# A change to a kernel

A Trainium2 kernel in raw Bass. Each change is traced through the code before it is run; then its result is given, and at the end why.

## The inputs

From the reference program:

~~~python
D_MODEL = 1024
BATCH = 1
SEQ = 256
DEPTH = 1
CHUNK = 64
PLE_DIM = 256
HEAD_DIM = 64
SWA_HEADS = 8
SWA_KV_HEADS = 2
SWA_GROUP = SWA_HEADS // SWA_KV_HEADS
WINDOW = 128
SWA_BLOCK = WINDOW
FOX_HEADS = 8
FOX_BLOCK = 128
D_FF = 4 * D_MODEL
N_BRANCH = 2
RMS_EPS = 1e-6
SWA_Q = SWA_HEADS * HEAD_DIM
SWA_KV = SWA_KV_HEADS * HEAD_DIM
FOX_W = FOX_HEADS * HEAD_DIM
GATE_W = N_BRANCH * D_MODEL
SPLIT_POINTS = tuple(np.cumsum([SWA_Q, SWA_KV, SWA_KV, FOX_W, FOX_W, FOX_W, FOX_HEADS]).tolist())
D_IN = SPLIT_POINTS[-1] + GATE_W
N_HEADS_A = 8
HEAD_DIM_A = 64
ROT_DIM = HEAD_DIM_A // 4
ROPE_THETA = 500000.0
N_HEADS_IDX = 8
HEAD_DIM_IDX = 64
TOPK_MAX = 256
Q_BLOCK = 128
N_HEADS_R = 4
HEAD_DIM_RK = 128
HEAD_DIM_RV = 256
RET_CHUNK = 128
RET_THETA = 10000.0
D_FF_2 = 2816
NORM_EPS = 1e-6
NEG = -1e30
D_IN_2 = sum(SPLIT_SIZES)
_drawn_inputs = setup_inputs
def setup_inputs(seed=0):
    out = dict(first_inputs(seed))
    for name, value in second_inputs(seed + 1).items():
        if name != "x":
            out[name + "_2"] = value
    return out
def setup_inputs(seed=0):
    import zlib
    import numpy as np
    out = dict(_drawn_inputs(seed))
    spreads = {}
    factors = {'g_mix': 6.805,
     'swa_sinks': 8.0,
     'g_mlp': 3.138,
     'g_ple': 132.809,
     'g_final': 2.716,
     'b_ada_2': 4.975,
     'norm1_w_2': 8.0,
     'gn_w_2': 8.0,
     'norm2_w_2': 8.0,
     'final_norm_w_2': 24.104}
    for name, (base, spread) in spreads.items():
        noise = np.random.default_rng([zlib.crc32(name.encode()), seed]).standard_normal(out[name].shape)
        drawn = base * np.exp(spread * noise) if base else spread * noise
        out[name] = __import__('jax').numpy.asarray(drawn.astype(out[name].dtype))
    for name, factor in factors.items():
        out[name] = (out[name] * factor).astype(out[name].dtype)
    return out
~~~

## The kernel

This version passes the check below. Parts that the changes do not touch are left out, as marked.

~~~python
from contextlib import ExitStack
import numpy as np
import concourse.bass as bass
from concourse import mybir
P = 128
F32 = mybir.dt.float32
F32R = mybir.dt.float32r
BF16 = mybir.dt.bfloat16
ALU = mybir.AluOpType
ACT = mybir.ActivationFunctionType
AX = mybir.AxisListType
SEQ = 256
TILES = SEQ // P
D = 1024
KT = D // P
HD = 64
HEADS = 8
# ... lines 18 to 31 left out
AHEAD = 3
# ... lines 33 to 35 left out
V_GMIX, V_GMLP, V_GPLE, V_NORM1, V_NORM2, V_GN, V_BADA, V_C = 0, 8, 16, 24, 32, 40, 48, 96
# ... lines 37 to 57 left out
    for dim, theta, c0, s0 in ((16, 500000.0, C_COS_A, C_SIN_A), (R_DK, 10000.0, C_COS_R, C_SIN_R)):
# ... lines 59 to 76 left out
        self.count = [0] * RAW
    def add(self, loads, slot=None):
# ... lines 79 to 90 left out
def build(nc, x, p, g_mix, w_in, b_forget, swa_sinks, w_br_swa, w_br_fox, w_mix_out, g_mlp, w_ff1, w_ff2,
# ... lines 92 to 105 left out
    U_BR = len(st.slot)
    for w in (w_br_swa[0], w_br_fox[0]):
        for half in range(2):
            for kp in range(2):
                st.add([(0, 512, pair(w, kp, 512 * half, 512))])
    U_MO = len(st.slot)
    for half, kp in SQUARE:
# ... lines 113 to 123 left out
    U_FFE = len(st.slot)
    for kk in range(4):
        st.add([(0, 512, wide(ff2, 4 * (FF_CHUNKS - 1) + kk))])
    U_PP = len(st.slot)
    for kk in range(2):
        st.add([(0, 512, wide(w_ple_proj[0], kk))])
    U_PG = len(st.slot)
    for half, kp in SQUARE:
        st.add([(0, 512, pair(w_ple_gate[0], kp, 512 * half, 512))])
    U_IN2 = len(st.slot)
# ... lines 134 to 138 left out
    for half in range(2):
# ... lines 140 to 142 left out
    for half in range(2):
# ... lines 144 to 146 left out
    for half, kp in SQUARE:
# ... lines 148 to 167 left out
    with ExitStack() as ctx:
        def sb(name, shape, dt=F32):
            return ctx.enter_context(nc.sbuf_tensor(name, shape, dt))
        sems = {}
        def sem(name):
            if name not in sems:
                sems[name] = ctx.enter_context(nc.semaphore(name))
            return sems[name]
        raw = sb("raw", [P, RAW, 2, 512])
        w_hi = sb("w_hi", [P, SPLIT, 2, 512], F32R)
        w_lo = sb("w_lo", [P, SPLIT, 2, 512], F32R)
        xT_hi = sb("xT_hi", [P, KT, SEQ], F32R)
        xT_lo = sb("xT_lo", [P, KT, SEQ], F32R)
        sT_hi = sb("sT_hi", [P, KT, SEQ], F32R)
        sT_lo = sb("sT_lo", [P, KT, SEQ], F32R)
        h = sb("h", [P, TILES, D])
        nat = sb("nat", [P, 2, TILES, 512])
        junk = sb("junk", [P, 512], BF16)
        cst = sb("cst", [P, C_COLS])
        zero_r = sb("zero_r", [P, P], F32R)
        identr = sb("identr", [P, P], F32R)
        slope_id = sb("slope_id", [P, HEADS, P], F32R)
        rstd_id = sb("rstd_id", [P, TILES, P])
        swa_dist = sb("swa_dist", [P, KEYS], F32R)
# ... lines 192 to 203 stand in the diff
        at = [0]
        def sm(n):
            at[0] += n
            assert at[0] <= 640
# ... lines 208 to 223 left out
        lf = sm(16).rearrange("p (t n) -> p t n", t=2)
# ... lines 225 to 227 left out
        ada_col = sm(32)
        iw = sm(16).rearrange("p (t n) -> p t n", t=2)
        top8 = sm(16).rearrange("p (t n) -> p t n", t=2)
        gate_a1 = sm(8)
        gate_a2 = sm(8)
# ... lines 233 to 237 left out
        def z(c0, *dims):
            n = int(np.prod(dims))
            assert c0 + n <= Z.shape[1]
            v = Z[:, c0:c0 + n]
            if len(dims) == 2:
                v = v.rearrange("p (a b) -> p a b", a=dims[0])
            if len(dims) == 3:
                v = v.rearrange("p (a b c) -> p a b c", a=dims[0], b=dims[1])
            return v
# ... lines 247 to 254 left out
        gates = z(6400, TILES, 2, D)
        ada_acc = z(0, 6 * D)
        ada_raw = z(6 * D, 4, 1536)
        p_sb = z(6 * D + 6144, TILES, SEQ)
# ... lines 259 to 265 stand in the diff
        work = z(3200, KEYS)
        decay = z(1536, R_HEADS, KEYS)
        qsT = z(3584, 4, SEQ)
        ksT = z(4608, 4, SEQ)
# ... lines 270 to 272 left out
        vr = z(8704, TILES, D)
        gr = z(10752, TILES, D)
        gates2 = {(0, 0): z(3584, TILES, 512), (0, 1): z(4608, TILES, 512), (1, 0): z(5632, TILES, 512), (1, 1): z(12800, TILES, 512)}
        temp = z(13824, 3, 512)
        grow2 = z(10752, D)
# ... lines 278 to 280 left out
        B = ctx.enter_context(nc.psum_tensor("B", [P, 8, 512], F32))
        landed = [sem(f"landed{i}") for i in range(RAW)]
        hi_done, lo_done, units_used = sem("hi_done"), sem("lo_done"), sem("units_used")
# ... lines 284 to 287 left out
        def _(sp):
# ... lines 289 to 311 left out
            for u in range(U_FFE, U_FNL):
# ... lines 313 to 330 left out
                    sp.wait_ge(sem("y_ready"), TILES + 2 * t + half + 1)
                    sp.dma_start(out[0, t * P:(t + 1) * P, 512 * half:512 * half + 512],
                                 h[:, t, 512 * half:512 * half + 512]).then_inc(sem("stored"), 16)
# ... lines 334 to 339 stand in the diff
            roots = [0]
            def root(k, n=1, t0=0, t1=TILES):
                roots[0] += 1
# ... lines 343 to 353 left out
            root(1)
            with pool.Fori(1, KT) as kt:
                for q in range(4):
# ... lines 357 to 368 stand in the diff
            pool.dma_start(decay.rearrange("p r n -> p (r n)"), decay_dram).then_inc(sem("decay_in"), 16)
            for i in range(R_HEADS):
                pool.wait_ge(sem("gvar"), i + 1)
# ... lines 372 to 378 left out
        def _(act):
            done = [0]
            def split_hi(u, n, landed_at, used_at):
                act.wait_ge(landed[st.slot[u]], landed_at)
                if used_at is not None:
                    act.wait_ge(units_used, used_at)
                nc.scalar.activation(w_hi[:, u % SPLIT, :, 0:n], raw[:, st.slot[u], :, 0:n], ACT.Copy).then_inc(hi_done, 1)
            def split_to(u_last):
                for u in range(done[0], u_last + 1):
                    split_hi(u, spans(u), st.landed[u], u - SPLIT + 1 if u >= SPLIT else None)
                done[0] = max(done[0], u_last + 1)
            wt = [0]
            def wide_hi(banks, dst, kt0, scale=None, bias=None):
                for i, b in enumerate(banks):
                    act.wait_ge(sem("wt_done"), wt[0] + 1)
                    for kk in range(2):
                        kt = kt0 + 2 * i + kk
# ... lines 396 to 424 left out
            def head_pt(n):
# ... lines 426 to 428 left out
                nc.scalar.activation(probT[:, n % 2, :], B[:, 6, 0:KEYS], ACT.Copy).then_inc(sem("pt_copied"), 1)
            def head_out_hi(m, kt):
                act.wait_ge(sem("pv_done"), 2 * m + 2)
                nc.scalar.activation(sT_hi[:, kt, :], B[:, 7, (m % 2) * SEQ:(m % 2 + 1) * SEQ], ACT.Copy).then_inc(sem("aT_hi"), 1)
# ... lines 433 to 436 left out
            act.dma_start(vrows[V_BADA:V_BADA + 48, :], b_ada_2.rearrange("(k p) -> k p", p=P)).then_inc(sem("vectors_in"), 16)
            act.dma_start(vrows[V_C:V_C + 8, :], c_2[0].rearrange("(k p) -> k p", p=P)).then_inc(sem("vectors_in"), 16)
            act.wait_ge(sem("vec_T"), 1)
            nc.scalar.activation(vec[:, :], B[:, 7, 0:V_ROWS], ACT.Copy).then_inc(sem("vec_done"), 1)
# ... lines 441 to 449 left out
            act.wait_ge(units_used, 4)
# ... lines 451 to 457 left out
            last.then_inc(sem("evac"), 1)
            for c in range(1, 5):
                split_to(4 * c + 3 + AHEAD)
                act.wait_ge(units_used, 4 * c + 4)
                if 2 <= c < 4:
                    act.wait_ge(sem("natT_bank"), 2 * c - 3)
                for t in range(TILES):
                    bank = B[:, 2 * (c % 2) + t, :]
# ... lines 466 to 470 left out
                last.then_inc(sem("evac"), 1)
# ... lines 472 to 478 left out
                if c == 3:
                    act.wait_ge(sem("cum_done"), 1)
                    nc.scalar.activation(cum[:, 0, :], B[0:HEADS, 7, 0:SEQ], ACT.Copy)
                    nc.scalar.activation(cum[:, 2, :], B[0:HEADS, 7, 0:SEQ], ACT.Copy, scale=-1.0).then_inc(sem("cum_hi"), 1)
            for n in range(2 * HEADS + 4):
                u = 20 + n
                split_to(u + AHEAD)
                if n < 16 and n % 4 == 3:
                    c = 5 + n // 4
                    act.wait_ge(units_used, u + 1)
# ... lines 489 to 492 left out
                    last.then_inc(sem("evac"), 1)
# ... lines 494 to 510 left out
            nc.scalar.activation(ctmp, vec[:, V_C:V_C + 8], ACT.Tanh, scale=0.5).then_inc(sem("c_tanh"), 1)
# ... lines 512 to 519 left out
            def hidden_hi():
                for i, b in enumerate((2, 3)):
                    nc.scalar.activation(xT_hi[:, 2 * i:2 * i + 2, :], B[:, b, :].rearrange("p (k n) -> p k n", k=2),
                                         ACT.Copy).then_inc(sem("hid_hi"), 1)
            split_to(U_FF + 3 + AHEAD)
            act.wait_ge(sem("rstd_done"), 2)
            act.wait_ge(units_used, U_FF + 4)
            relu2(2)
            with act.Fori(1, FF_CHUNKS) as j:
                act.wait_ge(sem("hid_T"), j * 2)
                hidden_hi()
                def loop_split(r):
                    u = U_FFL + r
                    act.wait_ge(landed[st.slot[u]], j * 16 + (st.landed[u] - 16))
                    act.wait_ge(units_used, j * 8 + (u - SPLIT - 7))
                    nc.scalar.activation(w_hi[:, u % SPLIT, :, :], raw[:, st.slot[u], :, :], ACT.Copy).then_inc(hi_done, 1)
                for r in range(AHEAD, 7):
                    loop_split(r)
                act.wait_ge(units_used, j * 8 + (U_FFL - 4))
                relu2(j * 2 + 2)
                for r in range(7, 8 + AHEAD):
                    loop_split(r)
            done[0] = U_FFE + AHEAD
            act.wait_ge(sem("hid_T"), 2 * FF_CHUNKS)
            hidden_hi()
# ... lines 545 to 559 stand in the diff
                                         scale=half_rstd[:, 1, t:t + 1]).then_inc(sem("pg_exp"), 1)
                if half == 0:
                    act.wait_ge(sem("hg_done"), 2)
                    squares(3, 0)
                    squares(4, 0, pg)
            act.wait_ge(sem("h_done"), 12)
# ... lines 566 to 571 stand in the diff
                                     scale=0.5).then_inc(sem("gate_b"), 1)
                if i == 1:
                    act.wait_ge(sem("mod_1"), 1)
                    wide_hi((2, 3), xT_hi, 0, gate_a1, ada_col[:, 0:8])
            wide_hi((4, 5), xT_hi, 4, gate_a1, ada_col[:, 0:8])
            act.wait_ge(sem("y_ready"), TILES)
            for q in range(60):
                u = U_IN2 + q
                split_to(u + AHEAD)
                c = q // 4
                if q % 4 == 3:
                    act.wait_ge(units_used, u + 1)
                    if c in (2, 3, 5, 6):
                        act.wait_ge(sem("natT_bank"), {2: 9, 3: 10, 5: 12, 6: 14}[c])
                    for t in range(TILES):
                        bank = B[:, 2 * (c % 2) + t, :]
                        if c == 1:
                            for dup in range(2):
                                to_nat(1, t, bank[:, 0:HD], 1.0, nat[:, 1, t, dup * HD:(dup + 1) * HD])
                            last = to_nat(1, t, bank[:, HD:HD + 8], HEADS ** -0.5, iw[:, t, :])
                        elif c in (0, 2, 3, 5, 6):
                            last = to_nat((0, 1, 0, 1, 0, 0, 1)[c], t, bank, {0: HD ** -0.5, 2: -HD ** -0.5}.get(c, 1.0))
                        elif c == 4:
                            last = to_nat(0, t, bank, 1.0, vs[:, t, :])
# ... lines 596 to 603 left out
                    last.then_inc(sem("evac"), 1)
# ... lines 605 to 637 left out
            act.wait_ge(sem("mod_2"), 1)
            wide_hi((2, 3), xT_hi, 0, gate_a2, ada_col[:, 16:24])
            wide_hi((4, 5), xT_hi, 4, gate_a2, ada_col[:, 16:24])
            def ffn_hi(par, count):
                act.wait_ge(sem("ffn_T"), count)
                nc.scalar.activation(sT_hi[:, 2 * par:2 * par + 2, :], B[:, 2 + par, :].rearrange("p (k n) -> p k n", k=2),
                                     ACT.Copy).then_inc(sem("ffn_hi"), 1)
# ... lines 645 to 648 left out
            act.wait_ge(units_used, U_FN + 4)
            ffn_tanh(0)
            with act.Fori(0, (FN_CHUNKS - 1) // 2) as i:
                def ffn_split(q):
# ... lines 653 to 655 left out
                    act.wait_ge(units_used, i * 12 + (u - SPLIT + 1))
                    nc.scalar.activation(w_hi[:, u % SPLIT, :, :], raw[:, st.slot[u], :, :], ACT.Copy).then_inc(hi_done, 1)
                for half in range(2):
# ... lines 659 to 661 left out
                    act.wait_ge(units_used, i * 12 + (U_FNL + 6 * half + 4))
# ... lines 663 to 677 left out
        def _(dve):
            done = [0]
            chain = [0]
            def link(ins):
                chain[0] += 1
                ins.then_inc(sem("dve_chain"), 1)
                dve.wait_ge(sem("dve_chain"), chain[0])
            def split_to(u_last):
                for u in range(done[0], u_last + 1):
                    dve.wait_ge(hi_done, u + 1)
                    n = spans(u)
                    nc.vector.tensor_tensor(w_lo[:, u % SPLIT, :, 0:n], raw[:, st.slot[u], :, 0:n],
                                            w_hi[:, u % SPLIT, :, 0:n].bitcast(F32), ALU.subtract).then_inc(lo_done, 1)
                done[0] = max(done[0], u_last + 1)
# ... lines 692 to 706 left out
            def mean_square(k, count, link_it=False):
                dve.wait_ge(sem("squares"), count)
                return nc.vector.scalar_tensor_tensor(ms[:, k, :], sq[:, k, 0, :], EPS, sq[:, k, 1, :], ALU.add, ALU.add)
            def copy_T(k, dst, banks, n):
                for i, b in enumerate(banks):
# ... lines 712 to 716 left out
            def head_min(n, swa):
                dve.wait_ge(sem("scores_done"), n + 1)
                for t, (k0, k1) in enumerate(TILE_KEYS):
                    last = nc.vector.tensor_reduce(rmin[:, n, t:t + 1], B[:, 4 + n % 2, k0:k1], AX.X, ALU.min)
                if swa:
                    link(last)
                    last = nc.vector.tensor_scalar(rmin[:, n, :], rmin[:, n, :], nsink[:, n:n + 1], None, ALU.min)
                last.then_inc(sem("rmin_done"), 1)
            def head_norm(n, swa):
                dve.wait_ge(sem("exp_done"), n + 1)
                if swa:
                    link(nc.vector.tensor_tensor(psum_e[:, n, :], psum_e[:, n, :], esink[:, n, :], ALU.add))
                link(nc.vector.reciprocal(rden[:, n, :], psum_e[:, n, :]))
                for t, (k0, k1) in enumerate(TILE_KEYS):
                    last = nc.vector.tensor_scalar(prob[:, n % 2, k0:k1], prob[:, n % 2, k0:k1], rden[:, n, t:t + 1], None, ALU.mult)
                last.then_inc(sem("probs_done"), 1)
            def head_out_lo(m, kt):
                dve.wait_ge(sem("aT_hi"), m + 1)
# ... lines 735 to 741 stand in the diff
            wide_lo((2, 3), xT_hi, xT_lo, 4, V_GMIX)
            split_to(1)
            mean_square(0, 4).then_inc(sem("ms_done"), 1)
            dve.wait_ge(sem("rstd_done"), 1)
            nc.vector.tensor_scalar(half_rstd[:, 0, :], rstd[:, 0, :], 0.5, None, ALU.mult).then_inc(sem("half_done"), 1)
            nc.vector.tensor_scalar(nr8, rstd[:, 0, :], -HD ** -0.5, None, ALU.mult).then_inc(sem("nr8_done"), 1)
# ... lines 748 to 753 left out
            for i in range(HEADS):
                nc.vector.tensor_scalar(slope_id[:, i, :], ident, 2.0 ** -(i + 1), None, ALU.mult)
                last = nc.vector.tensor_copy(pick[:, i, :], cst[0:HEADS, C_IDENT + i:C_IDENT + i + 1].to_broadcast([HEADS, P]))
            last.then_inc(sem("tables"), 1)
            dve.wait_ge(sem("sinks_in"), 16)
            nc.vector.tensor_scalar(nsink, sink, -1.0, None, ALU.mult).then_inc(sem("nsink"), 1)
            dve.wait_ge(sem("nsink"), 1)
            split_to(AHEAD + 3)
            dve.wait_ge(sem("forget_in"), 16)
            dve.wait_ge(sem("evac"), 1)
# ... lines 764 to 766 left out
            split_to(7 + AHEAD)
            copy_T(0, kaT, (4,), 2)
            dve.wait_ge(sem("f_act"), 3)
            nc.vector.scalar_tensor_tensor(lf, fz, 0.0, fa, ALU.min, ALU.subtract).then_inc(sem("log_f"), 1)
            for k, dst in ((1, qaT), (2, qbT), (3, kbT)):
                split_to(4 * k + 7 + AHEAD)
                copy_T(k, dst, (4, 5), 2)
                if k == 2:
                    dve.wait_ge(sem("cum_hi"), 1)
                    link(nc.vector.tensor_tensor(cum[:, 1, :], B[0:HEADS, 7, 0:SEQ], cum[:, 0, :].bitcast(F32), ALU.subtract))
                    nc.vector.tensor_scalar(cum[:, 3, :], cum[:, 1, :].bitcast(F32), -1.0, None, ALU.mult).then_inc(sem("cum_lo"), 1)
            for n in range(2 * HEADS + 4):
                split_to(20 + n + AHEAD)
                if n < 16:
                    head_min(n, n < HEADS)
                if 0 <= n - 1 < 16:
# ... lines 783 to 807 stand in the diff
            split_to(U_MO + 5 + AHEAD)
            dve.wait_ge(units_used, U_MO + 6)
            for t in range(TILES):
                add_h(t, 0, 4 + t, 0.5)
            split_to(U_MO + 6 + AHEAD)
            wide_lo((2, 3), sT_hi, sT_lo, 0, V_GMLP)
            split_to(U_MO + 7 + AHEAD)
            dve.wait_ge(units_used, U_MO + 8)
# ... lines 816 to 819 left out
            link(nc.vector.tensor_scalar(ctmp, ctmp, 0.5, 0.5, ALU.mult, ALU.add))
            link(nc.vector.tensor_tensor(silu_c, ctmp, vec[:, V_C:V_C + 8], ALU.mult))
            split_to(U_FF + 1 + AHEAD)
            wide_lo((4, 5), sT_hi, sT_lo, 4, V_GMLP)
            split_to(U_FF + 3 + AHEAD)
            for q in range(4):
                dve.wait_ge(sem(f"ada_in{q}"), 16)
                nc.vector.tensor_scalar(ada_acc[:, 1536 * q:1536 * (q + 1)], ada_raw[:, q, :], silu_c[:, 0:1], None,
                                        ALU.mult).then_inc(sem("ada_used"), 1)
            def hidden_lo():
                for i, b in enumerate((2, 3)):
                    nc.vector.tensor_tensor(xT_lo[:, 2 * i:2 * i + 2, :], B[:, b, :].rearrange("p (k n) -> p k n", k=2),
                                            xT_hi[:, 2 * i:2 * i + 2, :].bitcast(F32), ALU.subtract).then_inc(sem("hid_lo"), 1)
            with dve.Fori(1, FF_CHUNKS) as j:
                dve.wait_ge(sem("ada_used"), j * 4)
# ... lines 835 to 838 left out
                for r in range(AHEAD, 8 + AHEAD):
                    u = U_FFL + r
                    dve.wait_ge(hi_done, j * 8 + (u - 7))
                    nc.vector.tensor_tensor(w_lo[:, u % SPLIT, :, :], raw[:, st.slot[u], :, :],
                                            w_hi[:, u % SPLIT, :, :].bitcast(F32), ALU.subtract).then_inc(lo_done, 1)
                    if r % 2 == 0:
                        q = r // 2 - 2
                        dve.wait_ge(sem(f"ada_in{q}"), j * 16 + 16)
                        dve.wait_ge(sem("ada_used"), j * 4 + (q - 3))
                        nc.vector.scalar_tensor_tensor(ada_acc[:, 1536 * q:1536 * (q + 1)], ada_raw[:, q, :], silu_now,
                                                       ada_acc[:, 1536 * q:1536 * (q + 1)], ALU.mult, ALU.add).then_inc(sem("ada_used"), 1)
            done[0] = U_FFE + AHEAD
            dve.wait_ge(sem("hid_hi"), 2 * FF_CHUNKS)
            hidden_lo()
# ... lines 853 to 867 stand in the diff
                add_h(t, 0, 4 + t)
            for t in range(TILES):
                add_h(t, 1, 6 + t)
            wide_lo((4, 5), sT_hi, sT_lo, 0, V_GPLE)
            split_to(U_PG)
            wide_lo((6, 7), sT_hi, sT_lo, 4, V_GPLE)
            split_to(U_PG + 2)
            mean_square(2, 12).then_inc(sem("ms_done"), 1)
# ... lines 876 to 887 stand in the diff
                    nc.vector.tensor_tensor(v, hv, g_row[:, 512 * half:512 * half + 512], ALU.mult).then_inc(sem("hg_done"), 1)
            link(mean_square(3, 20))
            link(nc.vector.tensor_tensor(ms[:, 4, :], sq[:, 4, 0, :], sq[:, 4, 1, :], ALU.add))
            nc.vector.scalar_tensor_tensor(ms[:, 4, :], ms[:, 3, :], EPS, ms[:, 4, :], ALU.mult, ALU.add).then_inc(sem("ms_done"), 1)
            def scaled_identity(k, roots):
                dve.wait_ge(sem("rstd_done"), roots)
                for t in range(TILES):
                    nc.vector.tensor_scalar(rstd_id[:, t, :], ident, rstd[:, k, t:t + 1], None, ALU.mult).then_inc(sem("rstd_id"), 1)
            def wide_lo_affine(banks, hi, lo, kt0, a, b, count):
                for i, bk in enumerate(banks):
# ... lines 898 to 901 left out
                    if count + k >= 4:
                        dve.wait_ge(sem("affine_lo"), (count + k) // 2 - 1)
                    for kk in range(2):
                        nc.vector.tensor_scalar(v[:, kk, :], B[:, bk, kk * SEQ:(kk + 1) * SEQ], a[:, k + kk:k + kk + 1],
                                                b[:, k + kk:k + kk + 1], ALU.mult, ALU.add).then_inc(sem("affine"), 1)
# ... lines 907 to 912 stand in the diff
            for t in range(TILES):
                nc.vector.tensor_scalar(h[:, t, :], pg[:, t, :], rstd[:, 3, t:t + 1], None, ALU.mult).then_inc(sem("y_ready"), 1)
            def rotate(x1, x2, cos, sin, shape):
# ... lines 916 to 918 left out
                nc.vector.tensor_tensor(v[0], x1, cos, ALU.mult)
                nc.vector.tensor_tensor(v[1], x2, sin, ALU.mult)
                link(nc.vector.tensor_tensor(v[2], x1, sin, ALU.mult))
                nc.vector.tensor_tensor(x1, v[0], v[1], ALU.subtract)
                link(nc.vector.tensor_tensor(x2, x2, cos, ALU.mult))
# ... lines 924 to 932 left out
            ROPE = {4: (4, HEADS), 8: (5, 2), 12: (6, HEADS), 16: (7, HEADS)}
            COPY = {8: (4, iqT, (6, 7), 2), 12: (5, ikT, (6,), 1), 16: (6, qsT, (6, 7), 2), 20: (7, ksT, (6, 7), 2),
                    28: (8, qrT, (6, 7), 2), 32: (9, krT, (6, 7), 2)}
            for q in range(60):
                u = U_IN2 + q
# ... lines 938 to 941 left out
                if q in ROPE:
                    dve.wait_ge(sem("evac"), 9 + c)
                    rope(*ROPE[q])
                if q in (24, 28):
                    dve.wait_ge(sem("evac"), 9 + c)
                    rope_full(8 if q == 24 else 9)
                if q in (40, 44):
                    dve.wait_ge(sem("evac"), 9 + c)
                    for t in range(TILES):
                        v = gr[:, t, 512 * (c - 10):512 * (c - 9)]
                        nc.vector.scalar_tensor_tensor(v, v, 1.0, B[:, 2 * ((c - 1) % 2) + t, :], ALU.add, ALU.mult).then_inc(sem("gr_done"), 1)
# ... lines 953 to 963 left out
                if 21 <= q < 29:
                    i = q - 21
                    if i == 0:
                        dve.wait_ge(sem("index_sum"), HEADS)
# ... lines 968 to 983 left out
                if q >= 44 and (q - 44) % 3 == 0 and (q - 44) // 3 < R_HEADS:
# ... lines 985 to 989 left out
                    nc.vector.tensor_tensor(prob[:, i % 2, :], B[:, 4 + i % 2, 0:KEYS], decay[:, i, :], ALU.mult).then_inc(sem("decayed"), 1)
# ... lines 991 to 1005 left out
                if q >= 48 and (q - 48) % 3 == 0 and (q - 48) // 3 < R_HEADS:
                    i = (q - 48) // 3
                    dve.wait_ge(sem("og_done"), i + 1)
                    for t in range(TILES):
                        v = gr[:, t, i * R_DV:(i + 1) * R_DV]
                        nc.vector.tensor_tensor(v, nat[:, i % 2, t, 0:R_DV], v, ALU.mult).then_inc(sem("y_gated"), 1)
            wide_lo((4, 5), xT_hi, xT_lo, 0, V_GN)
            wide_lo((6, 7), xT_hi, xT_lo, 4, V_GN)
            def merge2(half, bank_a, bank_b, count):
                for t in range(TILES):
                    for g, bank in ((0, bank_a), (1, bank_b)):
                        v = gates2[g, half][:, t, :]
                        nc.vector.scalar_tensor_tensor(v, v, 1.0, B[:, bank + t, :], ALU.add, ALU.mult).then_inc(sem("gated"), 1)
                for t in range(TILES):
                    dve.wait_ge(sem("gated"), count + 2 * t + 2)
# ... lines 1021 to 1030 left out
            dve.wait_ge(units_used, U_RP + 4)
            dve.wait_ge(sem("evac"), 24)
            merge2(0, 2, 4, 8)
            split_to(U_WO + 2)
            dve.wait_ge(units_used, U_WO)
# ... lines 1036 to 1040 left out
            dve.wait_ge(units_used, U_WO + 6)
# ... lines 1042 to 1044 left out
            dve.wait_ge(units_used, U_WO + 8)
# ... lines 1046 to 1051 left out
            def ffn_lo(par, count):
                dve.wait_ge(sem("ffn_hi"), count)
                nc.vector.tensor_tensor(sT_lo[:, 2 * par:2 * par + 2, :], B[:, 2 + par, :].rearrange("p (k n) -> p k n", k=2),
                                        sT_hi[:, 2 * par:2 * par + 2, :].bitcast(F32), ALU.subtract).then_inc(sem("ffn_lo"), 1)
            def ffn_hidden(par, count):
                dve.wait_ge(sem("ffn_tanh"), count)
                a = ffn_gate[:, par, :].rearrange("p (t n) -> p t n", t=2)
                nc.vector.scalar_tensor_tensor(a, a, 1.0, B[:, 0:2, 0:256], ALU.add, ALU.mult).then_inc(sem("ffn_silu"), 1)
                dve.wait_ge(sem("ffn_silu"), count)
# ... lines 1061 to 1064 left out
            with dve.Fori(0, (FN_CHUNKS - 1) // 2) as i:
                def ffn_split(q):
                    u = U_FNL + q
                    dve.wait_ge(hi_done, i * 12 + (u + 1))
                    nc.vector.tensor_tensor(w_lo[:, u % SPLIT, :, :], raw[:, st.slot[u], :, :],
                                            w_hi[:, u % SPLIT, :, :].bitcast(F32), ALU.subtract).then_inc(lo_done, 1)
# ... lines 1071 to 1084 left out
            for t in range(TILES):
# ... lines 1086 to 1089 left out
                for half in range(2):
                    hv = h[:, t, 512 * half:512 * half + 512]
                    nc.vector.scalar_tensor_tensor(hv, hv, rstd[:, 6, t:t + 1], grow2[:, 512 * half:512 * half + 512], ALU.mult,
                                                   ALU.mult).then_inc(sem("y_ready"), 1)
        @block.tensor
        def _(pe):
# ... lines 1096 to 1099 left out
            def unit_pair(u, xh, xl, kt0, banks, first, last, n=None):
# ... lines 1101 to 1107 left out
                m.then_inc(units_used, 1)
            def unit_wide(u, xh, xl, kt, banks, first, last):
# ... lines 1110 to 1115 left out
                m.then_inc(units_used, 1)
# ... lines 1117 to 1148 left out
            for c in range(5):
                banks = (2 * (c % 2), 2 * (c % 2) + 1)
                for kp in range(4):
# ... lines 1152 to 1156 left out
                    if c >= 2 and kp == 0:
                        pe.wait_ge(sem("evac"), c - 1)
                    pe.wait_ge(lo_done, u + 1)
                    unit_pair(u, xT_hi, xT_lo, 2 * kp, banks, kp == 0, kp == 3)
                if c >= 1:
                    k = c - 1
                    pe.wait_ge(sem("evac"), c)
# ... lines 1164 to 1167 left out
                    else:
                        transposes((4, 5), lambda t, kk: nat[:, k % 2, t, kk * P:(kk + 1) * P], "natT_bank")
                if c == 2:
                    pe.wait_ge(sem("log_f"), 1)
# ... lines 1172 to 1178 stand in the diff
                c = u // 4
                kp = u % 4
                if n < 16:
                    if kp == 0:
                        pe.wait_ge(sem("evac"), c - 1)
                    pe.wait_ge(lo_done, u + 1)
                    unit_pair(u, xT_hi, xT_lo, 2 * kp, (2 * (c % 2), 2 * (c % 2) + 1), kp == 0, kp == 3)
                else:
                    i = n - 16
                    if i == 0:
                        pe.wait_ge(sem("aT_lo"), 4)
                        pe.wait_ge(sem("evac"), 8)
                    if i == 2:
                        pe.wait_ge(sem("evac"), 9)
                    pe.wait_ge(lo_done, u + 1)
                    unit_pair(u, sT_hi, sT_lo, 2 * (i % 2), ((2, 3), (0, 1))[i // 2], i % 2 == 0, i % 2 == 1)
                if n < 16:
# ... lines 1196 to 1202 left out
                    if n < HEADS:
# ... lines 1204 to 1238 left out
            for i, (half, kp) in enumerate(SQUARE):
# ... lines 1240 to 1243 left out
                pe.wait_ge(lo_done, U_MO + i + 1)
# ... lines 1245 to 1266 left out
            with pe.Fori(1, FF_CHUNKS) as j:
# ... lines 1268 to 1270 left out
                for r in range(4):
# ... lines 1272 to 1274 left out
                    unit_wide(U_FFL + 4 + r, xT_hi, xT_lo, r, acc, False, False)
                pe.wait_ge(sem("squared"), j * 2 + 2)
                hidden_T()
            pe.wait_ge(sem("p_in"), 16)
            transposes((0,), lambda t, k: p_sb[:, t, k * P:(k + 1) * P], "pT_done")
            for r in range(4):
                if r == 0:
# ... lines 1282 to 1296 stand in the diff
                pe.wait_ge(sem("h_done"), 6 + 2 * r)
                transposes(((4, 5), (6, 7))[r], half_rows(h, r), "wt_done")
            for i, (half, kp) in enumerate(SQUARE):
                if half == 0:
                    pe.wait_ge(sem("wt_lo"), 12 + (kp + 1 if kp else 2))
                elif kp == 0:
# ... lines 1303 to 1315 stand in the diff
                        k = 4 * half + 2 * i + kk
                        for t in range(TILES):
                            if scales is not None:
# ... lines 1319 to 1325 left out
            pe.wait_ge(sem("gate_b"), 2)
            normed_T((4, 5), pg, 1, None)
            NAT_T = {7: (4, (6, 7), 2), 11: (5, (6,), 1), 15: (6, (6, 7), 2), 19: (7, (6, 7), 2), 27: (8, (6, 7), 2), 31: (9, (6, 7), 2)}
            for q in range(60):
                u = U_IN2 + q
# ... lines 1331 to 1333 left out
                elif kp == 0 and c >= 2:
                    pe.wait_ge(sem("evac"), 9 + c - 1)
# ... lines 1336 to 1338 left out
                unit_pair(u, xT_hi, xT_lo, 2 * kp, (2 * (c % 2), 2 * (c % 2) + 1), kp == 0, kp == 3)
# ... lines 1340 to 1355 left out
                if 33 <= q < 41:
                    n = q - 17
                    if n == 16:
                        pe.wait_ge(sem("selected"), 1)
                        pe.wait_ge(sem("index_relu"), HEADS)
# ... lines 1361 to 1399 left out
            pe.wait_ge(sem("gn_half"), 1)
            transposes((6, 7), half_rows(gr, 1), "wt_done")
            for i in range(4):
                u = U_BR2 + i
                if i % 2 == 0:
                    pe.wait_ge(sem("evac"), 23 + i // 2)
# ... lines 1406 to 1482 left out
~~~

## The check

Each version is built for the chip and then run in the instruction-level simulator with its race detector on. The run must end, and the outputs must be finite and agree with the reference within bounds. A version can fail by a data race, a semaphore race, a deadlock, NaN or inf, wrong values, a read of memory that it has not written, or a refusal by the build. The simulator fills memory that was never written with NaN and refuses most reads of bytes that still belong to an earlier tile. The race detector takes semaphore waits and drains, with what follows from them, as order. Queue order serves between TensorE's matmuls and transposes, except in the row-tile case below; on another engine it does not order a compute instruction's write after an earlier compute instruction's read, whatever the distance. It also counts as data races, when nothing orders them, two engines on one PSUM bank and 32-partition quadrant, reads included; two matmuls from different row tiles of one tiling mode into one bank and quadrant; and two Pool instructions in which different Q7 cores both read or both write the same 16 partitions, the cores being counted from each operand's start partition. A wait on an engine's compute instruction covers its earlier compute instructions. Most reads of SBUF or PSUM bytes last written under another tensor's name are refused, padding included.

## Change 1, to the kernel above

~~~diff
--- before.py
+++ after.py
@@ -192,12 +192,13 @@
         causal_r = sb("causal_r", [P, KEYS], F32R)
         pick = sb("pick", [HEADS, HEADS, P], F32R)
         cum = sb("cum", [HEADS, 4, SEQ], F32R)
-        ones = sb("ones", [P, P])
+        ones_r = sb("ones_r", [P, P], F32R)
         vrows = sb("vrows", [P, P])
         vec = sb("vec", [P, V_ROWS])
         small = sb("small", [P, 640])
         gate_b = sb("gate_b", [P, 2, D])
-        Z = sb("Z", [P, 15560])
+        Z = sb("Z", [P, 15360])
+        ones = ones_r[:, :].bitcast(F32)
         ident = cst[:, C_IDENT:C_IDENT + P]
         causal = cst[:, C_CAUSAL:C_CAUSAL + KEYS]
         upper = cst[:, C_UPPER:C_UPPER + P]
@@ -259,7 +260,9 @@
         pp = z(6 * D, TILES, D)
         pg = z(8 * D, TILES, D)
         g_row = z(12800, D)
-        gate_bias = z(10240, 2 * D)
+        pp0 = z(6 * D, 512)
+        ada_hi, ada_lo = (v[:, :, :].rearrange("p k n -> p (k n)") for v in (xT_hi, xT_lo))
+        ADA_PARTS = [((0, 0, 2 * D),), ((0, 3 * D, 2 * D),), ((0, 2 * D, D), (D, 5 * D, D))]
         iqT = z(1536, 4, SEQ)
         ikT = z(2560, 1, SEQ)
         score = z(2816, KEYS)
@@ -334,6 +337,8 @@
             sp.wait_ge(sem("stored"), 64)
         @block.gpsimd
         def _(pool):
+            for i, v in enumerate((2, 5)):
+                pool.dma_start(gate_b[0:1, i, :], b_ada_2[None, v * D:(v + 1) * D]).then_inc(sem("gate_bias_in"), 16)
             pool.dma_start(sink, swa_sinks.partition_broadcast(P).rearrange("p a n -> p (a n)")).then_inc(sem("sinks_in"), 16)
             pool.dma_start(bf, b_forget.partition_broadcast(P).rearrange("p a n -> p (a n)")).then_inc(sem("forget_in"), 16)
             pool.dma_start(g_row, g_final[None, :].partition_broadcast(P).rearrange("p a n -> p (a n)")).then_inc(sem("g_row_in"), 16)
@@ -357,12 +362,10 @@
                     pool.wait_ge(sem("ada_used"), kt * 4 + (q - 3))
                     pool.dma_start(ada_raw[:, q, :], wa[:, bass.ds(kt, 1), 1536 * q:1536 * (q + 1)].rearrange("p k n -> p (k n)")).then_inc(sem(f"ada_in{q}"), 16)
             pool.wait_ge(sem("ada_used"), 4 * KT)
-            for i, v in enumerate((2, 5)):
-                pool.dma_start(gate_bias[0:1, i * D:(i + 1) * D], b_ada_2[None, v * D:(v + 1) * D]).then_inc(sem("gate_bias_in"), 16)
             pool.wait_ge(sem("gate_bias_in"), 32)
             for i, v in enumerate((2, 5)):
                 part = ada_acc[0:1, v * D:(v + 1) * D]
-                nc.gpsimd.tensor_tensor(part, part, gate_bias[0:1, i * D:(i + 1) * D], ALU.add).then_inc(sem("gate_bias_added"), 1)
+                nc.gpsimd.tensor_tensor(part, part, gate_b[0:1, i, :], ALU.add).then_inc(sem("gate_bias_added"), 1)
             root(2)
             root(3, 2)
             pool.wait_ge(sem("selected"), 1)
@@ -545,15 +548,28 @@
             act.wait_ge(sem("pT_done"), 1)
             nc.scalar.activation(xT_hi[:, 4:6, :], B[:, 0, :].rearrange("p (k n) -> p k n", k=2), ACT.Copy).then_inc(sem("pT_hi"), 1)
             split_to(U_FFE + 3 + AHEAD)
+            act.wait_ge(units_used, U_PP + 2)
+            nc.scalar.activation(pp0, B[:, 0, :], ACT.Copy).then_inc(sem("pp0_done"), 1)
+            act.wait_ge(sem("ada_used"), 4 * KT)
+            def ada_upper(i):
+                for c, v, n in ADA_PARTS[i]:
+                    nc.scalar.activation(ada_hi[:, c:c + n], ada_acc[:, v:v + n], ACT.Copy).then_inc(sem("ada_hi"), 1)
             wide_hi((4, 5), sT_hi, 0, V_GPLE)
             split_to(U_PG)
             wide_hi((6, 7), sT_hi, 4, V_GPLE)
             split_to(U_PG + 2)
             for half in range(2):
                 squares(2, half)
+            ada_upper(0)
             act.wait_ge(sem("half_done"), 2)
+            split_to(U_PG + 4)
+            act.wait_ge(sem("ada_cols"), 1)
+            ada_upper(1)
+            split_to(U_PG + 7)
+            act.wait_ge(sem("ada_cols"), 2)
+            act.wait_ge(sem("gate_bias_added"), 2)
+            ada_upper(2)
             for half in range(2):
-                split_to(U_PG + 2 * half + 5 + AHEAD)
                 act.wait_ge(units_used, U_PG + 2 * half + 6)
                 for t in range(TILES):
                     nc.scalar.activation(pg[:, t, 512 * half:512 * half + 512], B[:, 4 + 2 * half + t, :], ACT.Tanh,
@@ -566,6 +582,7 @@
             squares(3, 1)
             act.wait_ge(sem("hg_done"), 4)
             squares(4, 1, pg)
+            split_to(U_IN2)
             for i in range(4):
                 act.wait_ge(sem("gate_sum"), i + 1)
                 nc.scalar.activation(gate_b[:, i // 2, 512 * (i % 2):512 * (i % 2) + 512], B[:, 4 + i, :], ACT.Copy,
@@ -735,7 +752,7 @@
                 nc.vector.tensor_tensor(sT_lo[:, kt, :], B[:, 7, (m % 2) * SEQ:(m % 2 + 1) * SEQ],
                                         sT_hi[:, kt, :].bitcast(F32), ALU.subtract).then_inc(sem("aT_lo"), 1)
             nc.vector.memset(zero_r[:, :].bitcast(F32), 0.0)
-            nc.vector.memset(ones[:, :], 1.0).then_inc(sem("ones"), 1)
+            nc.vector.memset(ones, 1.0).then_inc(sem("ones"), 1)
             dve.wait_ge(sem("vec_done"), 1)
             wide_lo((0, 1), xT_hi, xT_lo, 0, V_GMIX)
             split_to(0)
@@ -783,25 +800,31 @@
                     head_norm(n - 1, n - 1 < HEADS)
                 if n >= 4 and n % 2 == 0 and n < 20:
                     head_out_lo(n // 2 - 2, n // 2 - 2)
-            def merge(half, bank_a, bank_b, count):
+            def gate_branch(g, half, bank):
                 for t in range(TILES):
-                    for g, bank in ((0, bank_a), (1, bank_b)):
-                        v = gates[:, t, g, 512 * half:512 * half + 512]
-                        nc.vector.scalar_tensor_tensor(v, v, 1.0, B[:, bank + t, :], ALU.add, ALU.mult).then_inc(sem("gated"), 1)
+                    v = gates[:, t, g, 512 * half:512 * half + 512]
+                    nc.vector.scalar_tensor_tensor(v, v, 1.0, B[:, bank + t, :], ALU.add, ALU.mult).then_inc(sem("gated"), 1)
+            def merge(half, count):
                 for t in range(TILES):
-                    dve.wait_ge(sem("gated"), count + 2 * t + 2)
+                    dve.wait_ge(sem("gated"), count + t + 1)
                     nc.vector.tensor_tensor(nat[:, half, t, :], gates[:, t, 0, 512 * half:512 * half + 512],
                                             gates[:, t, 1, 512 * half:512 * half + 512], ALU.add).then_inc(sem("mixed_done"), 1)
             def add_h(t, half, bank, factor=1.0):
                 v = h[:, t, 512 * half:512 * half + 512]
                 nc.vector.scalar_tensor_tensor(v, B[:, bank, :], factor, v, ALU.mult, ALU.add).then_inc(sem("h_done"), 1)
-            split_to(U_BR + 5 + AHEAD)
+            dve.wait_ge(sem("evac"), 9)
+            dve.wait_ge(units_used, U_BR + 2)
+            gate_branch(0, 0, 2)
+            dve.wait_ge(units_used, U_BR + 4)
+            gate_branch(0, 1, 0)
+            split_to(U_BR + 7)
             dve.wait_ge(units_used, U_BR + 6)
-            dve.wait_ge(sem("evac"), 9)
-            merge(0, 2, 4, 0)
+            gate_branch(1, 0, 4)
+            merge(0, 4)
+            dve.wait_ge(units_used, U_BR + 8)
+            gate_branch(1, 1, 6)
+            merge(1, 6)
             split_to(U_MO + 2)
-            dve.wait_ge(units_used, U_MO)
-            merge(1, 0, 6, 4)
             wide_lo((2, 3), xT_hi, xT_lo, 0)
             split_to(U_MO + 1 + AHEAD)
             wide_lo((0, 1), xT_hi, xT_lo, 4)
@@ -853,15 +876,6 @@
             dve.wait_ge(sem("pT_hi"), 1)
             nc.vector.tensor_tensor(xT_lo[:, 4:6, :], B[:, 0, :].rearrange("p (k n) -> p k n", k=2), xT_hi[:, 4:6, :].bitcast(F32),
                                     ALU.subtract).then_inc(sem("pT_lo"), 1)
-            split_to(U_FFE + 1 + AHEAD)
-            dve.wait_ge(sem("ada_cols"), 1)
-            for i, v in enumerate((0, 3)):
-                link(nc.vector.tensor_tensor(ada_col[:, 16 * i:16 * i + 16], B[:, 1, 16 * i:16 * i + 16],
-                                             vec[:, V_BADA + 8 * v:V_BADA + 8 * v + 16], ALU.add))
-                nc.vector.scalar_tensor_tensor((gate_a1, gate_a2)[i], ada_col[:, 16 * i + 8:16 * i + 16], 1.0,
-                                               vec[:, (V_NORM1, V_NORM2)[i]:(V_NORM1, V_NORM2)[i] + 8], ALU.add, ALU.mult)\
-                    .then_inc(sem(f"mod_{i + 1}"), 1)
-            nc.vector.tensor_scalar(vec[:, V_GN:V_GN + 8], vec[:, V_GN:V_GN + 8], 0.5, None, ALU.mult).then_inc(sem("gn_half"), 1)
             split_to(U_FFE + 3 + AHEAD)
             dve.wait_ge(units_used, U_FFE + 4)
             for t in range(TILES):
@@ -876,12 +890,23 @@
             dve.wait_ge(sem("rstd_done"), 3)
             nc.vector.tensor_scalar(half_rstd[:, 1, :], rstd[:, 2, :], 0.5, None, ALU.mult).then_inc(sem("half_done"), 1)
             dve.wait_ge(sem("g_row_in"), 16)
+            ada_parts = [0]
+            def ada_lower(i):
+                for c, v, n in ADA_PARTS[i]:
+                    ada_parts[0] += 1
+                    dve.wait_ge(sem("ada_hi"), ada_parts[0])
+                    nc.vector.tensor_tensor(ada_lo[:, c:c + n], ada_acc[:, v:v + n], ada_hi[:, c:c + n].bitcast(F32),
+                                            ALU.subtract).then_inc(sem("ada_lo"), 1)
+            ada_lower(0)
+            split_to(U_PG + 4)
+            ada_lower(1)
+            split_to(U_PG + 7)
+            ada_lower(2)
             for half in range(2):
-                split_to(U_PG + 2 * half + 5 + AHEAD)
                 for t in range(TILES):
                     v = pg[:, t, 512 * half:512 * half + 512]
                     dve.wait_ge(sem("pg_exp"), 2 * half + t + 1)
-                    link(nc.vector.scalar_tensor_tensor(v, v, 1.0, B[:, 2 * t + half, :], ALU.add, ALU.mult))
+                    link(nc.vector.scalar_tensor_tensor(v, v, 1.0, B[:, 2 * t + half, :] if t or half else pp0, ALU.add, ALU.mult))
                     hv = h[:, t, 512 * half:512 * half + 512]
                     nc.vector.scalar_tensor_tensor(hv, v, 0.5, hv, ALU.mult, ALU.add).then_inc(sem("h_done"), 1)
                     dve.wait_ge(sem("h_done"), 9 + 2 * half + t)
@@ -907,6 +932,15 @@
                     dve.wait_ge(sem("affine"), count + k + 2)
                     nc.vector.tensor_tensor(lo[:, k:k + 2, :], v, hi[:, k:k + 2, :].bitcast(F32), ALU.subtract).then_inc(sem("affine_lo"), 1)
             scaled_identity(4, 4)
+            dve.wait_ge(sem("ada_cols"), 2)
+            for i, v in enumerate((0, 3)):
+                link(nc.vector.tensor_tensor(ada_col[:, 16 * i:16 * i + 16], B[:, 0, 32 * i:32 * i + 32].rearrange("p (k c) -> p k c", c=2)[:, :, 0],
+                                             vec[:, V_BADA + 8 * v:V_BADA + 8 * v + 16], ALU.add))
+                nc.vector.scalar_tensor_tensor((gate_a1, gate_a2)[i], ada_col[:, 16 * i + 8:16 * i + 16], 1.0,
+                                               vec[:, (V_NORM1, V_NORM2)[i]:(V_NORM1, V_NORM2)[i] + 8], ALU.add, ALU.mult)\
+                    .then_inc(sem(f"mod_{i + 1}"), 1)
+            nc.vector.tensor_scalar(vec[:, V_GN:V_GN + 8], vec[:, V_GN:V_GN + 8], 0.5, None, ALU.mult).then_inc(sem("gn_half"), 1)
+            dve.wait_ge(sem("mod_1"), 1)
             wide_lo_affine((2, 3), xT_hi, xT_lo, 0, gate_a1, ada_col[:, 0:8], 0)
             split_to(U_IN2 + 1)
             wide_lo_affine((4, 5), xT_hi, xT_lo, 4, gate_a1, ada_col[:, 0:8], 0)
@@ -1172,7 +1206,7 @@
                     pe.wait_ge(sem("consts_in"), 16)
                     pe.wait_ge(sem("ones"), 1)
                     nc.tensor.matmul(B[0:HEADS, 7, 0:P], lf[:, 0, :], upper, start=True, stop=True)
-                    nc.tensor.matmul(B[0:HEADS, 7, P:SEQ], lf[:, 0, :], ones[:, :], start=True, stop=False)
+                    nc.tensor.matmul(B[0:HEADS, 7, P:SEQ], lf[:, 0, :], ones, start=True, stop=False)
                     nc.tensor.matmul(B[0:HEADS, 7, P:SEQ], lf[:, 1, :], upper, start=False, stop=True).then_inc(sem("cum_done"), 1)
             for n in range(2 * HEADS + 4):
                 u = 20 + n
@@ -1282,15 +1316,7 @@
                     pe.wait_ge(sem("hid_lo"), 2 * FF_CHUNKS)
                 pe.wait_ge(lo_done, U_FFE + r + 1)
                 unit_wide(U_FFE + r, xT_hi, xT_lo, r, acc, False, r == 3)
-                if r == 0:
-                    pe.wait_ge(sem("ada_used"), 4 * KT)
-                    for i, v in enumerate((0, 1, 3, 4)):
-                        for kt in range(KT):
-                            m = nc.tensor.matmul(B[:, 1, 8 * i + kt:8 * i + kt + 1], ada_acc[:, v * D + kt * P:v * D + (kt + 1) * P],
-                                                 ones[:, 0:1], start=True, stop=True)
-                    m.then_inc(sem("ada_cols"), 1)
             pe.wait_ge(sem("pT_lo"), 1)
-            pe.wait_ge(sem("mod_2"), 1)
             for r in range(2):
                 pe.wait_ge(lo_done, U_PP + r + 1)
                 unit_wide(U_PP + r, xT_hi, xT_lo, 4 + r, ((0, 1), (2, 3)), r == 0, r == 1)
@@ -1303,13 +1329,23 @@
                     pe.wait_ge(sem("wt_lo"), 16)
                 pe.wait_ge(lo_done, U_PG + i + 1)
                 unit_pair(U_PG + i, sT_hi, sT_lo, 2 * kp, (4 + 2 * half, 5 + 2 * half), kp == 0, kp == 3)
-            pe.wait_ge(sem("gate_bias_added"), 2)
+                if i in (2, 5):
+                    j = i // 3
+                    pe.wait_ge(sem("ada_lo"), j + 1)
+                    if j == 0:
+                        pe.wait_ge(sem("pp0_done"), 1)
+                    for k in range(2 * KT):
+                        col = B[:, 0, 32 * j + 2 * k:32 * j + 2 * k + 2]
+                        nc.tensor.matmul(col, ada_hi[:, k * P:(k + 1) * P], ones_r[:, 0:2], start=True, stop=False)
+                        m = nc.tensor.matmul(col, ada_lo[:, k * P:(k + 1) * P], ones_r[:, 0:2], start=False, stop=True)
+                    m.then_inc(sem("ada_cols"), 1)
+            pe.wait_ge(sem("ada_lo"), 4)
+            pe.wait_ge(sem("pg_exp"), 4)
             for i in range(4):
-                if i % 2 == 0:
-                    pe.wait_ge(sem("pg_exp"), 2 + i)
                 g, c0 = i // 2, 512 * (i % 2)
-                nc.tensor.matmul(B[:, 4 + i, :], ones[:, :], ada_acc[:, (2, 5)[g] * D + c0:(2, 5)[g] * D + c0 + 512], start=True,
-                                 stop=True).then_inc(sem("gate_sum"), 1)
+                nc.tensor.matmul(B[:, 4 + i, :], ones_r[:, :], ada_hi[:, g * D + c0:g * D + c0 + 512], start=True, stop=False)
+                nc.tensor.matmul(B[:, 4 + i, :], ones_r[:, :], ada_lo[:, g * D + c0:g * D + c0 + 512], start=False, stop=True)\
+                    .then_inc(sem("gate_sum"), 1)
             def normed_T(banks, src, half, scales):
                 for i, b in enumerate(banks):
                     for kk in range(2):
~~~

### Trace

1. Hunks in diff order.
- Tensors: `ones` becomes `ones_r` (F32R) with an F32 view; `Z` shrinks from 15560 to 15360 columns.
- Views: `gate_bias` goes; `pp0 = z(6*D, 512)`, `ada_hi`/`ada_lo` over `xT_hi`/`xT_lo`, and `ADA_PARTS` come.
- Pool: the two bias loads move to the start, into `gate_b[0:1, i, :]`; the add reads them there.
- ScalarE: `pp0` copy of bank 0, `ada_upper(0..2)`, new split calls, and `split_to(U_IN2)` after the squares.
- VectorE: memset through the view; `merge` split into `gate_branch` and `merge`; the `ada_cols` consumer moves after `scaled_identity(4, 4)`; `ada_lower(0..2)`; split calls change.
- TensorE: `ada_cols` matmuls move into the U_PG loop, bank 0; gate sums become hi plus lo pairs in banks 4 to 7; the `mod_2` and `gate_bias_added` waits go.

2. Do views still fit in `Z`? `temp = z(13824, 3, 512)` ends at 13824 + 1536 = 15360 and `g_row` at 13824. Both pass `assert c0 + n <= Z.shape[1]`. Views in left-out lines cannot be checked. `ones_r` is written by `nc.vector.memset(ones, 1.0)` under its own name, and TensorE's `wait_ge(sem("ones"), 1)` precedes later uses, so the bytes are defined.

3. Is `gate_b[0:1]` overwritten before Pool reads the biases? ScalarE writes `gate_b` after `gate_sum`, and before that it executes `act.wait_ge(sem("gate_bias_added"), 2)`. The Pool add follows `pool.wait_ge(sem("gate_bias_in"), 32)`, which is the full count of two DMAs; the Trainium skill's DMA page says only the full count means landed. Ordered both ways.

4. `merge` counts. `gate_branch(0,0)`, `(0,1)`, `(1,0)` bring `gated` to 2, 4, 6. `merge(0, 4)` waits for 5 and 6. `(1,1)` brings it to 8 and `merge(1, 6)` waits for 7 and 8. Branch 0 reads banks 2,3 after U_BR+2 and 0,1 after U_BR+4, matching `((2, 3), (0, 1))[i // 2]`. Counts agree.

5. Can `pp0` overwrite `ada_raw` bytes still being read? Columns 6144 to 6656 are the start of `ada_raw[:, 0]`. ScalarE waits for `units_used` U_PP+2; TensorE reached that after `pT_lo`, which VectorE raised after its whole ada loop. A wait on an engine's compute instruction covers its earlier compute instructions, so the reads are done. The same `units_used` wait clears `xT_hi` and `xT_lo` for reuse.

6. `ada` hand-offs. `ada_hi` counts 1, 2, then 3 and 4; `ada_lo` follows one for one. TensorE at i=2 waits `ada_lo` 1 and `pp0_done`, raises `ada_cols` 1; ScalarE waits that before `ada_upper(1)`. At i=5 the values are 2 and 2; then `ada_upper(2)`. TensorE waits `ada_lo` 4 before the gate sums. Each overwrite of `ada_hi` follows the matmuls that read it, and those follow the VectorE subtract. Closed.

7. Column layout: j=0 fills B columns 0 to 31 in pairs, j=1 fills 32 to 63; VectorE reads `32 * i:32 * i + 32` with `c=2` and takes `[:, :, 0]`, 16 values. Parts 0 and 1 are (0, 1) and (3, 4), matching `V_BADA + 8 * v` for v = 0 and 3. A later `start=True` clears the bank's bits but not its data, as the Trainium skill's PSUM page states, so finished columns keep their sums. Bank 0 was still needed for t=0, half=0, and that operand now comes from `pp0`; banks 1, 2 and 3 remain intact.

8. Does the U_PG section progress? U_PG has eight units, so U_IN2 = U_PG+8. Units 0 to 2 are split on both engines before anyone needs `ada_lo`. ScalarE issues `ada_upper(0)` before waiting for `half_done`, so VectorE's `ada_lower(0)` is served. Units 3 and 4 are split, then `ada_cols` 1 comes from TensorE after unit 2; `ada_upper(1)`, then splits to U_PG+7 follow. SPLIT is in a left-out line, but unit 5's split depends only on units already runnable if SPLIT is about AHEAD+1. Then `ada_cols` 2, part 2, and `pg_exp` 4 are reachable. `hg_done` 2 comes from VectorE's half 0, which needs only `pg_exp` 2. No cycle here.

9. What replaced the removed `split_to(U_PG + 2 * half + 5 + AHEAD)`? With half=1 and AHEAD=3 it reached U_PG+10 = U_IN2+2 on both engines. Now ScalarE reaches U_PG+7 and later `split_to(U_IN2)`, whose range ends with u = U_IN2. After that call `hi_done` stands at U_IN2+1, since each split adds one and VectorE waits for `u + 1`.

10. Who needs more? VectorE, after `wide_lo_affine((2, 3), ...)`, still runs `split_to(U_IN2 + 1)`. Its own `done` is U_PG+8 = U_IN2, so it processes u = U_IN2 and u = U_IN2+1. The second executes `dve.wait_ge(hi_done, U_IN2 + 2)`. When does ScalarE give that increment? Following its stream after `split_to(U_IN2)`: the first two `gate_sum` copies, the `mod_1` wait and `wide_hi((2, 3), ...)`, the other two `gate_sum` copies, `wide_hi((4, 5), ...)`, then `act.wait_ge(sem("y_ready"), TILES)`. Only after it comes `for q in range(60)` with `split_to(u + AHEAD)`, reaching U_IN2+3.

11. Can `y_ready` reach 2 without VectorE passing that split? The increments are `nc.vector.tensor_scalar(h[:, t, :], pg[:, t, :], ...).then_inc(sem("y_ready"), 1)`, placed directly after `wide_lo_affine((4, 5), ...)`, hence after `split_to(U_IN2 + 1)` on the same engine. The other printed increments are at the kernel's end. So ScalarE waits for VectorE's `y_ready`, and VectorE waits for ScalarE's `hi_done` of unit U_IN2+1.

12. Is there an escape? The rest of `wide_hi` is in left-out lines, but its arguments carry no unit number and its printed part only waits on `wt_done`. The hunk shows the lines between `squares(4, 1, pg)` and the gate loop contiguously, and only `split_to(U_IN2)` is there. In the earlier version `hi_done` already stood at U_IN2+3 here, so the wait was met at once; the change took that away.

13. Weighing: hand-offs, banks and counts before this point order correctly, and left-out `Z` views are a minor residue. The cycle in steps 10 and 11 is met on every schedule, because both sides are in-order streams with fixed waits. The forecast is a hang: ScalarE stopped at `y_ready` 2 and VectorE at `hi_done` U_IN2+2.

Verdict before the run: it deadlocks (chance of passing: 4 in 100).

### Result

The version deadlocked.

~~~text
DeadlockException: Deadlock detected!
simulate(): machine quiescent with 30 timeline(s) still parked — deadlock:
  core 0 I-1281: parked on SemWait { wait: SyncWait { sync_type: semaphore, id: 115, ant_name: Some("y_ready"), wait_mode: sem_ge_imm, wait_value: Some(2), wait_reg: None }, receive_overhead_ns: 4 }
  core 0 I-2463: parked on SemWait { wait: SyncWait { sync_type: semaphore, id: 108, ant_name: Some("hi_done"), wait_mode: sem_ge_imm, wait_value: Some(128), wait_reg: None }, receive_overhead_ns: 7 }
  core 0 I-296: parked on SemWait { wait: SyncWait { sync_type: semaphore, id: 109, ant_name: Some("lo_done"), wait_mode: sem_ge_imm, wait_value: Some(128), wait_reg: None }, receive_overhead_ns: 0 }
  core 0 I-4775: parked on SemWait { wait: SyncWait { sync_type: semaphore, id: 109, ant_name: Some("lo_done"), wait_mode: sem_ge_imm, wait_value: Some(128), wait_reg: None }, receive_overhead_ns: 29 }
[cut]
~~~

## Trying a fix

Steps 10 and 11 found this fault. The message's `y_ready` 2 is ScalarE's `TILES` wait; `hi_done` 128 is VectorE's U_IN2+2, so U_IN2 is 126. The two `lo_done` 128 waits need VectorE's same split. ScalarE must split U_IN2+1 before its `y_ready` wait, where `split_to(U_IN2)` stops one short.

~~~diff
--- before.py
+++ after.py
@@ -583,5 +583,5 @@
             act.wait_ge(sem("hg_done"), 4)
             squares(4, 1, pg)
-            split_to(U_IN2)
+            split_to(U_IN2 + 1)
             for i in range(4):
                 act.wait_ge(sem("gate_sum"), i + 1)
~~~

ScalarE now brings `hi_done` to 128 before the gate loop, so VectorE passes `split_to(U_IN2 + 1)` and raises `y_ready`. The added split needs a used ring slot and landed data; TensorE finishes all U_PG units without it, and the earlier version split one unit further here. No memory or semaphore is added. The remaining risk is a race or wrong value which the deadlock hid, mainly in left-out lines. Chance of passing: 85 in 100.

The patched version passed the check.

The pass confirms that one more split on ScalarE removes the deadlock, and the check found no second fault behind it; the patched version was not run on a chip. The patch cures the fault: it gives the missing `hi_done` increment and keeps the whole change, with one split placed ahead of the gate copies. Lowering VectorE's `split_to(U_IN2 + 1)` to `split_to(U_IN2)` would likely serve too, but was not run.

## Why change 1 failed

The rule that decides the case comes from the code: a wait is met only if its increments are issued on a path that does not itself depend on that wait.

Before the change, the removed splits took both engines past unit U_IN2+1, so VectorE's later `split_to(U_IN2 + 1)` had no unit left to wait for.

A chip would hang too (not run): the cycle lies in the kernel's own semaphore waits, and the Trainium skill's page on debugging hangs names unsatisfiable semaphore waits as a cause.

The trace in hindsight. The forecast of a deadlock was right, and steps 9 to 11, which decided it, hold.

One detail of step 12 is false: in the earlier version no wait was met at once at that point, because VectorE had itself split up to U_IN2+2 and its later `split_to(U_IN2 + 1)` ran over no unit. The forecast does not rest on that detail.

Step 12 rested on the left-out body of `wide_hi`, and step 8 on the unprinted SPLIT. The result settles both as far as the cycle needs: the run reached these waits, and no hidden split supplied the missing increment. Step 2's unseen `Z` views are covered by the patched version's pass, since the patch leaves `Z` alone. The trace named no second fault, and that pass shows none.

To carry over. When a change moves or trims the run-ahead splitting calls on two engines, recompute for each consumer split the highest unit that the producer has split by that point, and check that the producer's next split is not behind a wait which the consumer must satisfy afterwards.
